# A change to a kernel

A Trainium2 kernel in raw Bass. Each change is traced through the code before it is run; then its result is given, and at the end why.

## The inputs

From the reference program:

~~~python
D_MODEL = 1024
BATCH = 1
SEQ = 1024
DEPTH = 2
DEC_BATCH = 1
DEC_SEQ = 32
PAST_LEN = 512
CHUNK = 64
QBLK = 128
PLE_DIM = 256
ROPE_THETA = 500000.0
EPS = 1e-6
NEG_INF = -1e30
A_HEADS = 8
A_DH = 64
A_WIDTH = A_HEADS * 2 * A_DH
A_ROT = A_DH // 4
B_HEADS = 16
B_DH = 64
B_WIDTH = B_HEADS * B_DH
N_A = (DEPTH + 1) // 2
N_B = DEPTH // 2
kernel_name = 'hybrid_diffattn_stickbreak_stream_step'
_drawn_inputs = setup_inputs
def setup_inputs(seed: int = 0) -> dict:
    key = jax.random.key(seed)
    ks = jax.random.split(key, 24)
    f32 = jnp.float32
    def nrm(k, shape, scale=1.0):
        return jax.random.normal(k, shape, f32) * scale
    return {
        'x_prompt': nrm(ks[0], (BATCH, SEQ, D_MODEL)),
        'x_sample': nrm(ks[1], (DEC_BATCH, DEC_SEQ, D_MODEL)),
        'cache_a_k': nrm(ks[2], (N_A, DEC_BATCH, PAST_LEN, A_HEADS, 2, A_DH)),
        'cache_a_v': nrm(ks[3], (N_A, DEC_BATCH, PAST_LEN, A_HEADS, 2 * A_DH)),
        'cache_b_k': nrm(ks[4], (N_B, DEC_BATCH, PAST_LEN, B_HEADS, B_DH)),
        'cache_b_v': nrm(ks[5], (N_B, DEC_BATCH, PAST_LEN, B_HEADS, B_DH)),
        'p_prompt': nrm(ks[6], (DEPTH, BATCH, SEQ, PLE_DIM)),
        'p_sample': nrm(ks[7], (DEPTH, DEC_BATCH, DEC_SEQ, PLE_DIM)),
        'a_norm_g': 1.0 + nrm(ks[8], (N_A, D_MODEL), 0.02),
        'a_w_in': nrm(ks[9], (N_A, D_MODEL, 4 * A_WIDTH), D_MODEL ** -0.5),
        'a_lam_q1': nrm(ks[10], (N_A, A_DH), 0.1),
        'a_lam_k1': nrm(ks[11], (N_A, A_DH), 0.1),
        'a_lam_q2': nrm(ks[12], (N_A, A_DH), 0.1),
        'a_lam_k2': nrm(ks[13], (N_A, A_DH), 0.1),
        'a_subln_g': 1.0 + nrm(ks[14], (N_A, 2 * A_DH), 0.02),
        'a_w_out': nrm(ks[15], (N_A, A_WIDTH, D_MODEL), A_WIDTH ** -0.5),
        'b_norm_g': 1.0 + nrm(ks[16], (N_B, D_MODEL), 0.02),
        'b_w_in': nrm(ks[17], (N_B, D_MODEL, 4 * B_WIDTH), D_MODEL ** -0.5),
        'b_w_out': nrm(ks[18], (N_B, B_WIDTH, D_MODEL), B_WIDTH ** -0.5),
        'ple_w_proj': nrm(ks[19], (DEPTH, PLE_DIM, D_MODEL), PLE_DIM ** -0.5),
        'ple_w_gate': nrm(ks[20], (DEPTH, D_MODEL, D_MODEL), D_MODEL ** -0.5),
        'final_norm_g': 1.0 + nrm(ks[21], (D_MODEL,), 0.02),
    }
def setup_inputs(seed=0):
    import zlib
    import numpy as np
    out = dict(_drawn_inputs(seed))
    spreads = {}
    factors = {'a_norm_g': 2.985,
     'a_lam_q1': 8.0,
     'a_subln_g': 7.198,
     'b_norm_g': 8.066,
     'final_norm_g': 7.545,
     'cache_a_v': 2.882,
     'cache_b_k': 2.742,
     'a_lam_q2': 3.006}
    for name, (base, spread) in spreads.items():
        noise = np.random.default_rng([zlib.crc32(name.encode()), seed]).standard_normal(out[name].shape)
        drawn = base * np.exp(spread * noise) if base else spread * noise
        out[name] = __import__('jax').numpy.asarray(drawn.astype(out[name].dtype))
    for name, factor in factors.items():
        out[name] = (out[name] * factor).astype(out[name].dtype)
    return out
~~~

## The kernel

This version passes the check below. Parts that the changes do not touch are left out, as marked.

~~~python
import math
from contextlib import ExitStack
import numpy as np
import concourse.bass as bass
from concourse import mybir
F32 = mybir.dt.float32
F32R = mybir.dt.float32r
ACT = mybir.ActivationFunctionType
ALU = mybir.AluOpType
AX = mybir.AxisListType
P = 128
D = 1024
KT = D // P
SEQ, DEC, PAST = 1024, 32, 512
ROWS = SEQ + DEC
NT = SEQ // P
PADDED = SEQ + P
GROUPS = D // P
DH = 64
STAGES = 4
PB = PAST // P
# ... lines 22 to 25 left out
QC = 512
# ... lines 27 to 29 left out
CHUNKS = [(0, QC), (QC, QC), (SEQ, DEC)]
TILES = [(t, P) for t in range(NT)] + [(NT, DEC)]
OUT_SLOTS = STAGES * QC // D
CREDIT = 1
class Count:
    def __init__(self, per, r):
        self.per, self.r, self.seen = per, r, {}
    def nth(self, x, k):
        return self.r * self.per[x] + k + CREDIT
    def before(self, x):
        return self.nth(x, 0)
    def all(self, x):
        return self.nth(x, self.per[x])
# ... lines 43 to 45 left out
def semaphores(nc, ctx, name, per):
    made = {x: nc.alloc_semaphore(f"{name}_{x}") for x in per}
    sems = list(made.values())
# ... lines 49 to 53 left out
def start_credits(eng, S):
    for sem in S.values():
        eng.sem_inc(sem, CREDIT)
def three(pe, out, a, b, start, stop, **kw):
    pairs = [(a[0], b[0]), (a[1], b[0]), (a[0], b[1])]
    for n, (x, y) in enumerate(pairs):
        last = pe.matmul(out, x, y, start=start and n == 0, stop=stop and n == 2, **kw)
    return last
def out_weights(h, part, k):
    return h[part][:, :, :].rearrange("p k n -> p (k n)")[:, k * D:(k + 1) * D]
def norm_phase(nc, top, name, x_in, gain, ident, h, w_in, stage):
    with ExitStack() as ctx:
        sb = lambda n, s, dt=F32: ctx.enter_context(nc.sbuf_tensor(f"{name}_{n}", s, dt))
# ... lines 67 to 74 left out
        per = {"gain": 16, "x_even": 16, "x_odd": 16, "sum": 2, "log": 2, "rstd": 2, "h": 2,
            "turned": 2, "high": 2, "low": 2, "staged": 16, "fill": 1}
        S = semaphores(nc, ctx, name, per)
# ... lines 78 to 94 left out
        def _(sp):
# ... lines 96 to 105 left out
        def _(act):
# ... lines 107 to 118 left out
            def high(at, t, u, n):
                act.wait_ge(S["turned"], at.nth("turned", u + 1))
                act.activation(h[0][:, :, bass.ds(t * P, n)], ps[:, u, :, 0:n], ACT.Copy).then_inc(S["high"], 1)
            rounds(act, statistics, high)
        @block.vector
        def _(dve):
# ... lines 125 to 127 left out
            def scale(at, t, u, n):
                dve.wait_ge(S["rstd"], at.nth("rstd", u + 1))
                if after_first(t):
                    dve.wait_ge(S["low"], at.nth("low", u - 1))
                dve.scalar_tensor_tensor(out=hn[0:n, u, :], in0=xt[0:n, u, :], scalar=rstd[0:n, u:u + 1],
                                         in1=gb[0:n, :], op0=ALU.mult, op1=ALU.mult).then_inc(S["h"], 1)
            def low(at, t, u, n):
                dve.wait_ge(S["high"], at.nth("high", u + 1))
                cols = bass.ds(t * P, n)
                dve.tensor_tensor(h[1][:, :, cols], ps[:, u, :, 0:n], h[0][:, :, cols].bitcast(F32),
                                  ALU.subtract).then_inc(S["low"], 1)
            dve.wait_ge(S["gain"], 16 + 1)
            rounds(dve, scale, low)
        @block.tensor
        def _(pe):
            def turn(at, t, u, n):
                pe.wait_ge(S["h"], at.nth("h", u + 1))
                if after_first(t):
                    pe.wait_ge(S["low"], at.nth("low", u - 1))
# ... lines 147 to 150 left out
def attention_layer(nc, top, name, h, w_in, k_past, v_past, k_out, v_out, o_dram, w_out, consts, stage, core):
    ident = consts["ident"]
    with ExitStack() as ctx:
        sb = lambda n, s, dt=F32: ctx.enter_context(nc.sbuf_tensor(f"{name}_{n}", s, dt))
        pb = lambda n, s: ctx.enter_context(nc.psum_tensor(f"{name}_{n}", s, F32))
        w = [sb("w_high", [P, KT, QC], F32R), sb("w_low", [P, KT, QC], F32R)]
        tok = sb("tok", [P, NT + 1, 3 * P])
        qk = [sb("qk_high", [P, 2, PADDED], F32R), sb("qk_low", [P, 2, PADDED], F32R)]
        kp = sb("kp", [P, PB, P])
        vp = sb("vp", [P, PB, P])
        kpt = [sb("kpt_high", [P, PAST], F32R), sb("kpt_low", [P, PAST], F32R)]
        gate = sb("gate", [P, ROWS])
        gtmp = sb("gtmp", [P, 2, QC])
        o = sb("o", [P, ROWS])
        pj = pb("pj", [P, 3, 512])
        acc = pb("acc", [P, 512])
        sc = pb("sc", [P, 4, 512])
        table = dict(past=32, w_high=KT, w_low=KT, tok_ready=9, pj_tok=9, turned=10, turned_high=10,
                     turned_low=10, tok_stored=64, g_ready=3, g_raw=3, g_clamped=3, g_exp=3, g_log=3,
# ... lines 170 to 173 left out
        table.update(out_high=0, out_low=0, **{f"out_loaded{k}": 0 for k in range(KT)})
        table.update(core.TABLE)
        S = semaphores(nc, ctx, name, table)
        rows_ready = core.ROWS
        B = dict(tok=tok, qk=qk, kpt=kpt, vp=vp, gate=gate, gtmp=gtmp, o=o, pj=pj, acc=acc, sc=sc,
# ... lines 179 to 187 left out
        def out_raw(k):
            slot = k % OUT_SLOTS
            return stage[:, :, :].rearrange("p s n -> p (s n)")[:, slot * D:(slot + 1) * D]
# ... lines 191 to 198 left out
        def _(sp):
# ... lines 200 to 203 left out
            def body(r, more):
# ... lines 205 to 216 left out
                else:
                    for k in range(KT):
                        if k == 0:
                            sp.wait_ge(S["w_low"], at.all("w_low"))
# ... lines 221 to 225 left out
                for c, (c0, cn) in enumerate(CHUNKS):
                    sp.wait_ge(S["o_ready"], at.next("o_ready"))
                    sp.dma_start(o_dram[bass.ds(r, 1), :, c0:c0 + cn].rearrange("o p n -> p (o n)"),
                                 o[:, c0:c0 + cn]).then_inc(S[f"o_stored{c}"], 16)
            def send_rows(r, at):
                sp.wait_ge(S[rows_ready], at.nth(rows_ready, 9))
                for n, out in ((1, k_out), (2, v_out)):
                    cols = slice(n * P, (n + 1) * P)
                    sp.dma_start(out[0:SEQ, bass.ds(r * P, P)].rearrange("(t p) f -> p t f", p=P),
                                 tok[:, 0:NT, cols]).then_inc(S["tok_stored"], 16)
                    sp.dma_start(out[SEQ:ROWS, bass.ds(r * P, P)],
# ... lines 237 to 241 left out
        def turned_bank(n):
            return (acc[:, :], sc[:, 3, :], sc[:, 1, :])[n % TURN_BANKS]
# ... lines 244 to 246 left out
        def _(act):
# ... lines 248 to 251 left out
            def body(r, more):
# ... lines 253 to 255 left out
                def turned_high(n):
                    act.wait_ge(S["turned"], at.next("turned"))
                    if n <= NT:
                        t, m = TILES[n]
                        out, src = qk[0][:, :, t * P:t * P + m], pair_of(n)[:, :, 0:m]
                    else:
                        out, src = kpt[0][:, :], turned_bank(n)
                    act.activation(out, src, ACT.Copy).then_inc(S["turned_high"], 1)
                def gate_raw(c):
                    c0, cn = CHUNKS[c]
                    act.wait_ge(S["g_ready"], at.next("g_ready"))
                    act.wait_ge(S["o_ready"], at.before("o_ready"))
                    act.activation(gate[:, c0:c0 + cn], pj[:, 2, 0:cn], ACT.Copy).then_inc(S["g_raw"], 1)
# ... lines 269 to 278 left out
                for t, n in TILES:
                    act.wait_ge(S["pj_tok"], at.next("pj_tok"))
                    act.activation(tok[0:n, t, 0:P], pj[0:n, t % 2, 0:P], ACT.Copy, scale=DH ** -0.5)
                    act.activation(tok[0:n, t, P:], pj[0:n, t % 2, P:3 * P], ACT.Copy).then_inc(S["tok_ready"], 1)
# ... lines 283 to 288 left out
                def next_weights(k):
                    if more:
                        if k == 0:
                            act.wait_ge(S["g_ready"], at.all("g_ready"))
                        split_w_high(act, r + 1, k)
                    else:
                        if k == 0:
                            act.wait_ge(S["g_ready"], at.all("g_ready"))
# ... lines 297 to 301 left out
        def _(dve):
# ... lines 303 to 305 left out
            dve.memset(qk[0][:, :, ROWS:].bitcast(F32), 0.0)
            dve.memset(qk[1][:, :, ROWS:].bitcast(F32), 0.0)
# ... lines 308 to 313 left out
            def body(r, more):
                at = Count(table, r)
                def turned_low(n):
                    dve.wait_ge(S["turned_high"], at.next("turned_high"))
                    if n <= NT:
                        t, m = TILES[n]
                        cols = slice(t * P, t * P + m)
                        out, sub, src = qk[1][:, :, cols], qk[0][:, :, cols], pair_of(n)[:, :, 0:m]
                    else:
                        out, sub, src = kpt[1][:, :], kpt[0][:, :], turned_bank(n)
                    dve.tensor_tensor(out, src, sub.bitcast(F32), ALU.subtract).then_inc(S["turned_low"], 1)
                def gate_clamp(c):
                    c0, cn = CHUNKS[c]
# ... lines 327 to 329 left out
                    dve.tensor_scalar(gtmp[:, c % 2, 0:cn], gate[:, c0:c0 + cn], -SOFT_MAX, None,
                                      ALU.max).then_inc(S["g_clamped"], 1)
                def gate_soft(c):
                    c0, cn = CHUNKS[c]
                    g = gtmp[:, c % 2, 0:cn]
                    dve.wait_ge(S["g_log"], at.next("g_log"))
                    dve.scalar_tensor_tensor(out=g, in0=gate[:, c0:c0 + cn], scalar=-1.0, in1=g, op0=ALU.mult,
                                             op1=ALU.max).then_inc(S["g_soft"], 1)
                for k in range(NT + 2):
                    turned_low(k)
# ... lines 340 to 349 left out
        def _(pool):
            pool.wait_ge(S["fill"], 1 + 1)
            def body(r, more):
                at = Count(table, r)
                def gate_product(c):
                    c0, cn = CHUNKS[c]
                    g = gate[:, c0:c0 + cn]
# ... lines 357 to 361 left out
        def _(pe):
            pe.wait_ge(S["fill"], 1 + 1)
            def body(r, more):
                at = Count(table, r)
                pe.wait_ge(S["w_low"], at.all("w_low"))
                pe.wait_ge(S[core.PJ_LEFT], at.before(core.PJ_LEFT))
                def project(t, n):
                    pe.wait_ge(S["tok_ready"], at.nth("tok_ready", t - 1))
                    rows = slice(t * P, t * P + n)
                    for k in range(KT):
                        last = three(pe, pj[0:n, t % 2, 0:3 * P], [x[:, k, rows] for x in h],
                                     [x[:, k, 0:3 * P] for x in w], k == 0, k == KT - 1)
                    last.then_inc(S["pj_tok"], 1)
                def turn(n):
                    if n == 0:
                        pe.wait_ge(S["o_ready"], at.before("o_ready"))
                    if n >= TURN_BANKS:
                        pe.wait_ge(S["turned_low"], at.nth("turned_low", n - TURN_BANKS + 1))
                    bank = turned_bank(n)
                    if n <= NT:
# ... lines 382 to 385 left out
                        for a in range(2):
                            last = pe.transpose(bank[:, a * P:a * P + m], tok[0:m, t, a * P:(a + 1) * P],
                                                ident[0:m, 0:m])
                    else:
                        pe.wait_ge(S["past"], at.nth("past", 32))
                        for b in range(PB):
                            last = pe.transpose(bank[:, b * P:(b + 1) * P], kp[:, b, :], ident[:, :])
# ... lines 393 to 397 left out
                def gate_project(c):
                    c0, cn = CHUNKS[c]
                    if c == 0:
                        pe.wait_ge(S[core.G_LEFT], at.before(core.G_LEFT))
                    else:
                        pe.wait_ge(S["g_raw"], at.nth("g_raw", c))
                    for k in range(KT):
                        last = three(pe, pj[:, 2, 0:cn], [x[:, k, 3 * P:] for x in w],
                                     [x[:, k, c0:c0 + cn] for x in h], k == 0, k == KT - 1)
                    last.then_inc(S["g_ready"], 1)
                turn(NT - 1)
                gate_project(0)
                turn(NT)
                turn(NT + 1)
                pe.wait_ge(S["tok_ready"], at.all("tok_ready"))
                core.tensor(pe, at, S, B, gate_project)
            groups(pe, body)
class DifferentialAttention:
    UNITS = [(qb * P, P, (qb + 1) * P) for qb in range(NT)] + [(SEQ, DEC, PAST + DEC)]
    CHUNK_END = {3: 0, 7: 1, 8: 2}
    GATE_AT = (0, 3, 4)
    ROWS, PJ_LEFT, G_LEFT = "rope", "moved", "rstd"
    TABLE = dict(rope=9, pool_link=9, scores=18, neg_max=18, probs=18, weights=9, w_turned=14, moved=14,
# ... lines 421 to 423 left out
    def memory(self, sb):
        return dict(p=([sb(f"p{u}0", [P, SEQ]) for u in range(3)], [sb(f"p{u}1", [P, SEQ]) for u in range(2)]),
                    wt=sb("wt", [P, NT, QC]), wt_sample=sb("wt_sample", [P, PB + 1, DEC]), mean=sb("mean", [P, P]), eps=sb("eps", [P, 1]),
# ... lines 427 to 431 left out
    def groups_of(self, u):
        if u == NT:
            return [(0, PB, P), (PB, 1, DEC)]
        return [(k, min(4, u + 1 - k), P) for k in range(0, u + 1, 4)]
    def scores_of(self, u, c, B):
        q0, n, nk = self.UNITS[u]
        first = self.bank_of(u) * 512
        return B["sc"][0:n, 2 * c:2 * c + 2, :].rearrange("p a n -> p (a n)")[:, first:first + nk]
# ... lines 440 to 443 left out
    def sums_bank(c, B):
        return B["sc"][:, 0, :] if c == 2 else B["acc"][:, :]
    @staticmethod
    def var_bank(c, B):
        return B["sc"][:, 1, :] if c == 2 else B["pj"][:, 2, :]
    def gpsimd(self, pool, at, S, B, gate_product):
        tok, ra = B["tok"], B["ra"]
        for t, n in TILES:
            pool.wait_ge(S["tok_ready"], at.next("tok_ready"))
            pool.wait_ge(S["rope"], at.nth("rope", t))
            x = tok[0:n, t, 0:2 * P].rearrange("p (c d) -> p c d", d=DH)
# ... lines 455 to 462 left out
    def tensor(self, pe, at, S, B, gate_project):
        sc, pj, acc, wt, p = B["sc"], B["pj"], B["acc"], B["wt"], B["p"]
        ring = [0]
        def score(u, c):
            q0, n, nk = self.UNITS[u]
            if u >= 4:
                pe.wait_ge(S["probs"], at.nth("probs", 2 * (u - 1) + c + 1))
            elif u >= 2:
                pe.wait_ge(S["probs"], at.nth("probs", 2 * (u - 2) + c + 1))
            else:
                pe.wait_ge(S["probs"], at.before("probs"))
                pe.wait_ge(S["turned_low"], at.nth("turned_low", NT + 1 if u else 1))
            if n < P:
                pe.sem_inc(S["pe_tick"], 1)
            f = slice(c * DH, (c + 1) * DH)
            keys = [([x[f, 0:PAST] for x in B["kpt"]], 0, PAST), ([x[f, 1, SEQ:ROWS] for x in B["qk"]], PAST, DEC)
                    ] if u == NT else [([x[f, 1, k:min(k + 512, nk)] for x in B["qk"]], k, min(512, nk - k))
                                       for k in range(0, nk, 512)]
            for rhs, k, kn in keys:
                last = three(pe, sc[0:n, 2 * c + self.bank_of(u) + k // 512, k % 512:k % 512 + kn],
                             [x[f, 0, q0:q0 + n] for x in B["qk"]], rhs, True, True)
            last.then_inc(S["scores"], 1)
        def turn_weights(u):
            q0, n, nk = self.UNITS[u]
            pe.wait_ge(S["weights"], at.nth("weights", u + 1))
            for k0, nb, rows in self.groups_of(u):
# ... lines 489 to 492 left out
                bank = pj[0:rows, ring[0] % 2, 0:nb * n].rearrange("p (b n) -> p b n", n=n)
                for b in range(nb):
                    k = (k0 + b) * P
                    last = pe.transpose(bank[:, b, :], p[0][u % 3][0:n, k:k + rows], B["ident"][0:n, 0:n])
                last.then_inc(S["w_turned"], 1)
                ring[0] += 1
        def values(c):
            c0, cn = CHUNKS[c]
            if c == 0:
                pe.wait_ge(S["turned_low"], at.all("turned_low"))
                pe.wait_ge(S["o_ready"], at.before("o_ready"))
            elif c == 1:
                pe.wait_ge(S["o_ready"], at.nth("o_ready", 1))
            else:
                pe.wait_ge(S["probs"], at.all("probs"))
            pe.wait_ge(S["moved"], at.nth("moved", sum(len(self.groups_of(u)) for u in range({0: 4, 1: 8, 2: 9}[c]))))
            out = self.sums_bank(c, B)
            if c == 2:
                for b in range(PB):
                    pe.matmul(out[:, 0:cn], B["vp"][:, b, :], B["wt_sample"][:, b, :], start=b == 0, stop=False)
                last = pe.matmul(out[:, 0:cn], B["tok"][0:DEC, NT, 2 * P:], B["wt_sample"][0:DEC, PB, :],
                                 start=False, stop=True)
            else:
                blocks = 4 * (c + 1)
                for b in range(blocks):
                    q = max(0, b * P - c0)
                    last = pe.matmul(out[:, q:], B["tok"][:, b, 2 * P:], wt[:, b, q:],
                                     start=b == 0, stop=b == blocks - 1)
            last.then_inc(S["pv"], 1)
        def variance(c):
            cn = CHUNKS[c][1]
            pe.wait_ge(S["squared"], at.next("squared"))
            if c == 0:
                pe.wait_ge(S["g_raw"], at.all("g_raw"))
            elif c == 1:
# ... lines 528 to 530 left out
        for u in range(NT + 1):
            for c in range(2):
                score(u, c)
            if u - 3 in self.CHUNK_END:
                values(self.CHUNK_END[u - 3])
            if u >= 2:
                turn_weights(u - 2)
            if u in self.GATE_AT[1:]:
                gate_project(self.GATE_AT.index(u))
# ... lines 540 to 542 left out
        values(1)
        turn_weights(NT)
        values(2)
        variance(1)
        variance(2)
    def scalar(self, act, at, S, B, next_weights, gate):
        p, sc, wt = B["p"], B["sc"], B["wt"]
        gate_raw, gate_log, gate_sigmoid = gate
        ring = [0]
        def probs(u, c):
            q0, n, nk = self.UNITS[u]
# ... lines 554 to 559 left out
        def move(u):
            q0, n, nk = self.UNITS[u]
            if u == 4:
                act.wait_ge(S["pv"], at.nth("pv", 1))
            off = q0 % QC
            for k0, nb, rows in self.groups_of(u):
                act.wait_ge(S["w_turned"], at.next("w_turned"))
                bank = B["pj"][0:rows, ring[0] % 2, 0:nb * n].rearrange("p (b n) -> p b n", n=n)
                out = B["wt_sample"][0:rows, k0:k0 + nb, :] if u == NT else wt[0:rows, k0:k0 + nb, off:off + n]
                act.activation(out, bank, ACT.Copy).then_inc(S["moved"], 1)
                ring[0] += 1
        def square(c):
            cn = CHUNKS[c][1]
            act.wait_ge(S["pv"], at.next("pv"))
            act.wait_ge(S["g_done"], at.all("g_done"))
            act.activation(B["gtmp"][:, c % 2, 0:cn], self.sums_bank(c, B)[:, 0:cn], ACT.Square).then_inc(S["squared"], 1)
        def norm(c):
            c0, cn = CHUNKS[c]
            act.wait_ge(S["var"], at.next("var"))
            act.wait_ge(S[f"o_stored{c}"], at.before(f"o_stored{c}"))
            r = B["o"][:, c0:c0 + cn]
# ... lines 581 to 583 left out
        for u in range(NT + 1):
# ... lines 585 to 588 left out
                probs(u, c)
            if 2 <= u < NT:
                move(u - 2)
            if u - 2 in self.GATE_AT:
                gate_sigmoid(self.GATE_AT.index(u - 2))
            if u - 1 in self.GATE_AT:
                gate_log(self.GATE_AT.index(u - 1))
            if u in self.GATE_AT[1:]:
                gate_raw(self.GATE_AT.index(u))
            if u in (5, 6):
                next_weights(2 * (u - 5))
                next_weights(2 * (u - 5) + 1)
            if u == NT:
                for k in range(4, KT):
                    next_weights(k)
            if u == 6:
                square(0)
            if u == 7:
                norm(0)
        square(1)
        move(NT)
        square(2)
        norm(1)
        norm(2)
    def vector(self, dve, at, S, B, next_weights, gate):
        sc, p, mx, nm, sums = B["sc"], B["p"], B["mx"], B["nm"], B["sums"]
        def maxima(u, c):
            q0, n, nk = self.UNITS[u]
            dve.wait_ge(S["scores"], at.next("scores"))
            s = self.scores_of(u, c, B)
            if u < NT:
                dve.memset(s[0:CHUNK, nk - CHUNK:nk], NEG).then_inc(S["dve_link"], 1)
                dve.wait_ge(S["dve_link"], at.next("dve_link"))
            dve.reduce_max(mx[0:n, u % 2, c:c + 1], s, AX.X).then_inc(S["dve_link"], 1)
            dve.wait_ge(S["dve_link"], at.next("dve_link"))
            dve.tensor_scalar(nm[0:n, u % 2, c:c + 1], mx[0:n, u % 2, c:c + 1], -1.0, None, ALU.mult).then_inc(S["neg_max"], 1)
        def combine(u):
            q0, n, nk = self.UNITS[u]
            dve.wait_ge(S["probs"], at.next("probs"))
            dve.wait_ge(S["probs"], at.next("probs"))
            s, a, b = sums[0:n, u % 2], p[0][u % 3][0:n, 0:nk], p[1][u % 2][0:n, 0:nk]
            dve.reciprocal(s, s).then_inc(S["dve_link"], 1)
            dve.wait_ge(S["dve_link"], at.next("dve_link"))
            dve.tensor_scalar(s[:, 1:2], s[:, 1:2], self.neg_lam[0:n, 0:1], None, ALU.mult).then_inc(S["dve_link"], 1)
            dve.wait_ge(S["dve_link"], at.next("dve_link"))
            dve.tensor_scalar(b, b, s[:, 1:2], None, ALU.mult).then_inc(S["dve_link"], 1)
            dve.wait_ge(S["dve_link"], at.next("dve_link"))
            dve.scalar_tensor_tensor(out=a, in0=a, scalar=s[:, 0:1], in1=b, op0=ALU.mult, op1=ALU.add).then_inc(S["weights"], 1)
        def finish(c):
            c0, cn = CHUNKS[c]
            out = B["o"][:, c0:c0 + cn]
            dve.wait_ge(S["rstd"], at.next("rstd"))
            dve.wait_ge(S["g_done"], at.nth("g_done", c + 1))
            dve.tensor_tensor(out, self.sums_bank(c, B)[:, 0:cn], out, ALU.mult).then_inc(S["dve_link"], 1)
            dve.wait_ge(S["dve_link"], at.next("dve_link"))
            dve.scalar_tensor_tensor(out=out, in0=out, scalar=self.gain[:, 0:1],
                                            in1=B["gate"][:, c0:c0 + cn], op0=ALU.mult, op1=ALU.mult).then_inc(S["o_ready"], 1)
        gate_clamp, gate_soft = gate
        for u in range(NT + 1):
            if u == NT:
                combine(u - 1)
                finish(0)
            for c in range(2):
                maxima(u, c)
            if 1 <= u < NT:
                combine(u - 1)
            if u - 2 in self.GATE_AT:
                gate_soft(self.GATE_AT.index(u - 2))
            if u - 1 in self.GATE_AT:
                gate_clamp(self.GATE_AT.index(u - 1))
            if u == 6:
                next_weights(0)
                next_weights(1)
        for k in range(2, 6):
            next_weights(k)
        combine(NT)
        next_weights(KT - 2)
        next_weights(KT - 1)
        finish(1)
        finish(2)
# ... lines 669 to 675 stand in the diff
    SN = SB * DEC
    ROWS, PJ_LEFT, G_LEFT = "tok_ready", "pv", "g_raw"
    DIAG = sum(c < 2 and b >= 4 * c for c, b, _ in UNITS)
    TABLE = dict(z=N, clamped=N, exp=N, log=N, soft=N, after=N, a=N, running=24 - 4, r_zero=2, dve_link=DIAG + 5)
    def __init__(self, masks):
        self.masks = masks
    def memory(self, sb):
        return dict(m=[sb(f"m{i}", [P, QC]) for i in range(3)], s=[sb(f"s{i}", [P, QC]) for i in range(4)],
                    a=[sb(f"a{i}", [P, QC]) for i in range(4)], r=sb("r", [P, 2, 2, QC]),
                    rs=sb("rs", [P, 2, PB, DEC]), hide=sb("hide", [P, P], F32R),
                    unit=sb("unit", [P, P], F32R))
    def prepare(self, dve, B):
        dve.tensor_scalar(B["hide"][:, :], self.masks["strict"][:, :], -1.0, -NEG, ALU.add, ALU.mult)
        dve.tensor_copy(B["unit"][:, :], B["ident"][:, :])
    def span(self, s):
        c, b, hd = self.UNITS[s]
        q = max(0, b * P - c * QC)
        return q, QC - q, b >= 4 * c
    def views(self, s, B):
        if self.UNITS[s][0] == 2:
            first = s % self.SLOTS
            assert first + 1 < self.SLOTS
# ... lines 698 to 704 stand in the diff
        return sum(self.UNITS[x][0] < 2 and self.UNITS[x][1] > 0 for x in range(s))
# ... lines 706 to 732 stand in the diff
            slot, _, sp, _ = self.views(s, B)
            add = dict(start=False, stop=True, skip_group_check=True)
            pe.wait_ge(S["soft"], at.nth("soft", s + 1))
            if c == 2:
                for hd in range(2):
                    pe.matmul(slot[:, hd, PB * DEC:], B["unit"][:, :], B["hide"][:, 0:DEC], **add)
                    pe.matmul(slot[:, hd, 0:PB * DEC], ones[:, :], B["rs"][:, hd].rearrange("p b n -> p (b n)"), **add)
                    last = pe.matmul(slot[:, hd, :], tri[:, :], sp[:, hd, :], **add)
            else:
                q, n, masked = self.span(s)
                if masked:
                    pe.matmul(slot[:, 0:P], B["unit"][:, :], B["hide"][:, :], **add)
                if b < 4 * c + 3:
                    pe.wait_ge(S["running"], at.nth("running", self.running_before(s - 1)))
                    pe.matmul(slot, ones[:, :], B["r"][:, c, hd, q:], **add)
                last = pe.matmul(slot, tri[:, :], sp, **add)
            last.then_inc(S["after"], 1)
        def values(s):
            c, b, hd = self.UNITS[s]
            a = B["a"][s % 4]
            pe.wait_ge(S["a"], at.nth("a", s + 1))
            if s in (0, self.last_of(0) + 1, self.last_of(1) + 1):
                if c == 0:
                    pe.wait_ge(S["turned_low"], at.all("turned_low"))
                    pe.wait_ge(S["o_ready"], at.before("o_ready"))
                else:
                    pe.wait_ge(S["o_ready"], at.nth("o_ready", c))
            if c == 2:
                for b in range(self.SB):
                    for hd in range(2):
                        f = slice(hd * DH, (hd + 1) * DH)
                        v = B["vp"][:, b, f] if b < PB else B["tok"][:, NT, 2 * P + hd * DH:2 * P + (hd + 1) * DH]
                        col = hd * self.SN + b * DEC
                        last = pe.matmul(acc[f, 0:DEC], v, a[:, col:col + DEC], start=b == 0,
                                         stop=b == PB, skip_group_check=True)
            else:
                q = self.span(s)[0]
                f = slice(hd * DH, (hd + 1) * DH)
                last = pe.matmul(acc[f, q:], B["tok"][:, b, 2 * P + hd * DH:2 * P + (hd + 1) * DH], a[:, q:],
# ... lines 772 to 786 stand in the diff
            if s < self.N:
                m = self.views(s, B)[1]
                act.wait_ge(S["clamped"], at.next("clamped"))
                act.activation(m, m, ACT.Exp).then_inc(S["exp"], 1)
                act.wait_ge(S["exp"], at.next("exp"))
                act.activation(m, m, ACT.Ln, bias=1.0).then_inc(S["log"], 1)
            if s >= 2:
                j = s - 2
                slot, _, _, a = self.views(j, B)
                act.wait_ge(S["after"], at.next("after"))
                act.activation(a, slot, ACT.Exp).then_inc(S["a"], 1)
            if s - 1 in self.GATE_AT:
                gate_raw(self.GATE_AT.index(s - 1))
            if s - 3 in self.GATE_AT:
                gate_log(self.GATE_AT.index(s - 3))
            if s - 5 in self.GATE_AT:
                gate_sigmoid(self.GATE_AT.index(s - 5))
            if s in self.WEIGHTS_AT:
                next_weights(self.WEIGHTS_AT.index(s))
    def vector(self, dve, at, S, B, next_weights, gate):
        strict, strict_sample = self.masks["strict"], self.masks["strict_sample"]
        gate_clamp, gate_soft = gate
        dve.wait_ge(S["running"], at.before("running"))
        dve.wait_ge(S["after"], at.before("after"))
        for c in range(2):
            dve.memset(B["r"][:, c, :, :], 0.0).then_inc(S["r_zero"], 1)
        def softplus(s):
            c = self.UNITS[s][0]
            masked = c == 2 or self.span(s)[2]
            slot, m, sp, _ = self.views(s, B)
            dve.wait_ge(S["log"], at.next("log"))
            if s >= 4:
                dve.wait_ge(S["after"], at.nth("after", s - 3))
                dve.wait_ge(S["running"], at.nth("running", self.running_before(s - 3)))
            ins = dve.tensor_tensor(sp, slot, m, ALU.max)
            if not masked:
                ins.then_inc(S["soft"], 1)
            elif c < 2:
                ins.then_inc(S["dve_link"], 1)
                dve.wait_ge(S["dve_link"], at.next("dve_link"))
                dve.tensor_tensor(sp[:, 0:P], sp[:, 0:P], strict[:, :], ALU.mult).then_inc(S["soft"], 1)
            else:
                ins.then_inc(S["dve_link"], 1)
                dve.wait_ge(S["dve_link"], at.next("dve_link"))
                new = sp[:, :, PB * DEC:]
                dve.tensor_tensor(new, new, strict_sample[:, :, :], ALU.mult).then_inc(S["dve_link"], 1)
                dve.wait_ge(S["dve_link"], at.next("dve_link"))
                rs = B["rs"]
                dve.tensor_copy(rs[:, :, PB - 1, :], new).then_inc(S["dve_link"], 1)
                dve.wait_ge(S["dve_link"], at.next("dve_link"))
                for b in reversed(range(PB - 1)):
                    ins = dve.tensor_tensor(rs[:, :, b, :], rs[:, :, b + 1, :], sp[:, :, (b + 1) * DEC:(b + 2) * DEC],
                                            ALU.add)
                    if b:
                        ins.then_inc(S["dve_link"], 1)
                        dve.wait_ge(S["dve_link"], at.next("dve_link"))
                    else:
                        ins.then_inc(S["soft"], 1)
        def finish(c):
            c0, cn = CHUNKS[c]
            dve.wait_ge(S["pv"], at.next("pv"))
            dve.wait_ge(S["g_done"], at.nth("g_done", c + 1))
            dve.wait_ge(S[f"o_stored{c}"], at.before(f"o_stored{c}"))
            dve.tensor_tensor(B["o"][:, c0:c0 + cn], B["acc"][:, 0:cn], B["gate"][:, c0:c0 + cn], ALU.mult).then_inc(S["o_ready"], 1)
        for s in range(self.N + 4):
            if s < self.N:
                slot, m, _, _ = self.views(s, B)
                dve.wait_ge(S["z"], at.next("z"))
                if s >= 3:
                    dve.wait_ge(S["soft"], at.nth("soft", s - 2))
                else:
                    dve.wait_ge(S["soft"], at.before("soft"))
                dve.tensor_scalar(m, slot, SOFT_MAX, None, ALU.min).then_inc(S["clamped"], 1)
            if 1 <= s <= self.N:
                softplus(s - 1)
            for c in range(3):
                if s - 3 == self.last_of(c):
                    finish(c)
            if s - 2 in self.GATE_AT:
                gate_clamp(self.GATE_AT.index(s - 2))
            if s - 4 in self.GATE_AT:
                gate_soft(self.GATE_AT.index(s - 4))
            if s - 1 in self.WEIGHTS_AT:
                next_weights(self.WEIGHTS_AT.index(s - 1))
    def gpsimd(self, pool, at, S, B, gate_product):
        pool.wait_ge(S["r_zero"], at.all("r_zero"))
        for s, (c, b, hd) in enumerate(self.UNITS):
            if c < 2 and b > 0:
                q = self.span(s)[0]
                pool.wait_ge(S["soft"], at.nth("soft", s + 1))
                pool.wait_ge(S["after"], at.nth("after", s + 1))
                r = B["r"][:, c, hd, q:]
                pool.tensor_tensor(r, r, B["s"][s % 4][:, q:], ALU.add).then_inc(S["running"], 1)
            if s - 5 in self.GATE_AT:
                gate_product(self.GATE_AT.index(s - 5))
def mix_phase(nc, top, name, x_in, x_out, o_dram, p_in, w_gate, w_proj, ident, h,
              final_gain=None):
    with ExitStack() as ctx:
        sb = lambda n, s, dt=F32: ctx.enter_context(nc.sbuf_tensor(f"{name}_{n}", s, dt))
        pb = lambda n, s: ctx.enter_context(nc.psum_tensor(f"{name}_{n}", s, F32))
# ... lines 887 to 906 left out
        S = semaphores(nc, ctx, name, per)
# ... lines 908 to 916 left out
        def _(sp):
# ... lines 918 to 933 left out
            for k, src in enumerate(blocks):
# ... lines 935 to 947 left out
        def _(act):
# ... lines 949 to 1015 left out
        def _(dve):
# ... lines 1017 to 1075 left out
        def _(pe):
            def product(out, n, parts, weights, blocks, split_first=None):
                for half in range(2):
                    for k in range(blocks):
                        if split_first is not None and half == 0:
                            pe.wait_ge(S["w_low"], split_first + k + 1 + 1)
                        last = three(pe, out[0:n, half, :], [x[:, k, 0:n] for x in parts],
# ... lines 1083 to 1119 left out
def start_phase(nc, top, tables, lams, sub_gain, neg_lam, gain):
    lam_init = 0.8 - 0.6 * math.exp(-0.3 * 0)
    with ExitStack() as ctx:
        sb = lambda n, s: ctx.enter_context(nc.sbuf_tensor(f"lam_{n}", s, F32))
        rows, prod, dots = sb("rows", [P, 4, DH]), sb("prod", [P, 2, DH]), sb("dots", [P, 2])
# ... lines 1125 to 1128 left out
        def _(sp):
            for n, row in enumerate(lams):
                sp.dma_start(rows[:, n, :], row.to_broadcast([P, DH])).then_inc(loaded, 16)
# ... lines 1132 to 1136 left out
        def _(act):
# ... lines 1138 to 1141 left out
        def _(dve):
# ... lines 1143 to 1149 left out
def build(nc, A, out):
    y, ak, av, bk, bv = out
    top = ExitStack()
    with top:
        internal = lambda n, s: nc.dram_tensor(n, s, F32, kind="Internal").ap()
        x_mid = internal("x_mid", (ROWS, D))
        o_dram = internal("o_t", (GROUPS, P, ROWS))
# ... lines 1157 to 1159 left out
        h = [top.enter_context(nc.sbuf_tensor(f"h_{n}", [P, KT, ROWS], F32R)) for n in ("high", "low")]
        with ExitStack() as a:
            sb = lambda n, s: a.enter_context(nc.sbuf_tensor(n, s, F32))
# ... lines 1163 to 1168 left out
            stage = sb("stage_a", [P, STAGES, QC])
# ... lines 1170 to 1174 left out
        with ExitStack() as b:
            stage = b.enter_context(nc.sbuf_tensor("stage_b", [P, STAGES, QC], F32))
# ... lines 1177 to 1181 left out
def constants():
    half, theta = DH // 8, 500000.0
    inv = np.float32(theta) ** (-np.arange(half, dtype=np.float32) * np.float32(2.0) / np.float32(DH // 4))
    pos = np.zeros(PADDED, np.float32)
    pos[:SEQ] = np.arange(SEQ)
    pos[SEQ:ROWS] = PAST + np.arange(DEC)
# ... lines 1188 to 1196 left out
def kernel(**inputs):
# ... lines 1198 to 1217 left out
    out = [nc.dram_tensor(f"out_{n}", (ROWS, D), F32, kind="ExternalOutput").ap() for n in names]
# ... lines 1219 to 1221 left out
    p_, s_ = slice(0, SEQ), slice(SEQ, ROWS)
    shape = {"ak": (8, 2, DH), "av": (8, 2 * DH), "bk": (16, DH), "bv": (16, DH)}
    cut = lambda arr, n, rows: arr[rows].reshape(1, 1, -1, *shape[n])
    return (y[p_].reshape(1, SEQ, D), y[s_].reshape(1, DEC, D),
            cut(ak, "ak", p_), cut(av, "av", p_), cut(bk, "bk", p_), cut(bv, "bv", p_),
            cut(ak, "ak", s_), cut(av, "av", s_), cut(bk, "bk", s_), cut(bv, "bv", s_))
~~~

## The check

Each version is built for the chip and then run in the instruction-level simulator with its race detector on. The run must end, and the outputs must be finite and agree with the reference within bounds. A version can fail by a data race, a semaphore race, a deadlock, NaN or inf, wrong values, a read of memory that it has not written, or a refusal by the build. The simulator fills memory that was never written with NaN and refuses most reads of bytes that still belong to an earlier tile.

## Change 1, to the kernel above

~~~diff
--- before.py
+++ after.py
@@ -669,7 +669,8 @@
 class StickBreaking:
     UNITS = [(c, b, hd) for c in range(2) for b in reversed(range(4 * (c + 1))) for hd in range(2)] + [(2, 0, 0)]
     N = len(UNITS)
-    SLOTS = 4
+    PAIRS = N // 2
+    SLOTS = 6
     GATE_AT = (-2, 1, 5)
     WEIGHTS_AT = range(7, 7 + 2 * KT, 2)
     SB = PB + 1
@@ -698,7 +699,10 @@
             wide = lambda x: x[:, 0:2 * self.SN].rearrange("p (h n) -> p h n", h=2)
             return B["sc"][:, first:first + 2, 0:self.SN], wide(B["m"][s % 3]), wide(B["s"][s % 4]), wide(B["a"][s % 4])
         q, n, _ = self.span(s)
-        return tuple(x[:, q:q + n] for x in (B["sc"][:, s % self.SLOTS, :], B["m"][s % 3], B["s"][s % 4], B["a"][s % 4]))
+        return tuple(x[:, q:q + n] for x in (self.bank(s, B), B["m"][s % 3], B["s"][s % 4], B["a"][s % 4]))
+    def bank(self, s, B):
+        slot = s % self.SLOTS
+        return B["sc"][:, slot, :] if slot < 4 else B["pj"][:, slot - 4, :]
     def last_of(self, c):
         return max(s for s, x in enumerate(self.UNITS) if x[0] == c)
     def running_before(self, s):
@@ -706,27 +710,34 @@
     def tensor(self, pe, at, S, B, gate_project):
         sc, acc, qk = B["sc"], B["acc"], B["qk"]
         tri, ones = self.masks["neg_tri"], self.masks["neg_ones"]
-        def scores(s):
-            c, b, hd = self.UNITS[s]
-            slot = sc[:, s % self.SLOTS, :]
+        def scores(i):
+            s = 2 * i
+            c, b, _ = self.UNITS[s]
+            q = self.span(s)[0]
             if s >= self.SLOTS:
-                pe.wait_ge(S["a"], at.nth("a", s - self.SLOTS + 1 + (c == 2)))
+                pe.wait_ge(S["a"], at.nth("a", s + 2 - self.SLOTS))
             else:
                 pe.wait_ge(S["a"], at.before("a"))
-                pe.wait_ge(S["turned_low"], at.nth("turned_low", NT + 1 if s else 4))
-            if c == 2:
-                for b in range(self.SB):
-                    for hd in range(2):
-                        f = slice(hd * DH, (hd + 1) * DH)
-                        keys = [x[f, b * P:(b + 1) * P] for x in B["kpt"]] if b < PB else [x[f, 1, SEQ:] for x in qk]
-                        last = three(pe, self.views(s, B)[0][:, hd, b * DEC:(b + 1) * DEC], keys,
-                                     [x[f, 0, SEQ:ROWS] for x in qk], b == 0, True, skip_group_check=True)
-            else:
-                q, n, _ = self.span(s)
-                f = slice(hd * DH, (hd + 1) * DH)
-                c0 = c * QC
-                last = three(pe, slot[:, q:], [x[f, 1, b * P:(b + 1) * P] for x in qk],
-                             [x[f, 0, c0 + q:c0 + QC] for x in qk], True, True, skip_group_check=True)
+                pe.wait_ge(S["tok_ready"], at.all("tok_ready"))
+                pe.wait_ge(S["turned_low"], at.nth("turned_low", NT + 1))
+            high, low = qk
+            for n, (x, y) in enumerate(((high, high), (low, high), (high, low))):
+                for hd in range(2):
+                    f = slice(hd * DH, (hd + 1) * DH)
+                    last = pe.matmul(self.bank(s + hd, B)[:, q:], x[f, 1, b * P:(b + 1) * P],
+                                     y[f, 0, c * QC + q:(c + 1) * QC], start=n == 0, stop=n == 2,
+                                     skip_group_check=True)
+                    if n == 2:
+                        last.then_inc(S["z"], 1)
+        def sample_scores():
+            s = self.N - 1
+            pe.wait_ge(S["a"], at.nth("a", s - self.SLOTS + 2))
+            for b in range(self.SB):
+                for hd in range(2):
+                    f = slice(hd * DH, (hd + 1) * DH)
+                    keys = [x[f, b * P:(b + 1) * P] for x in B["kpt"]] if b < PB else [x[f, 1, SEQ:] for x in qk]
+                    last = three(pe, self.views(s, B)[0][:, hd, b * DEC:(b + 1) * DEC], keys,
+                                 [x[f, 0, SEQ:ROWS] for x in qk], b == 0, True, skip_group_check=True)
             last.then_inc(S["z"], 1)
         def after(s):
             c, b, hd = self.UNITS[s]
@@ -772,15 +783,20 @@
                                  start=b == 4 * c + 3, stop=b == 0, skip_group_check=True)
             if s == self.last_of(c):
                 last.then_inc(S["pv"], 1)
-        for s in range(self.N + 3):
-            if s < self.N:
-                scores(s)
-            if 2 <= s < self.N + 2:
-                after(s - 2)
-            if s >= 3:
-                values(s - 3)
-            if s in self.GATE_AT:
-                gate_project(self.GATE_AT.index(s))
+        for i in range(self.PAIRS + 3):
+            if i < self.PAIRS:
+                scores(i)
+            elif i == self.PAIRS:
+                sample_scores()
+            for s in range(2 * i - 2, 2 * i):
+                if 0 <= s < self.N:
+                    after(s)
+            for s in range(2 * i - 4, 2 * i - 2):
+                if 0 <= s < self.N:
+                    values(s)
+            for s in range(2 * i, 2 * i + 2):
+                if s in self.GATE_AT:
+                    gate_project(self.GATE_AT.index(s))
     def scalar(self, act, at, S, B, next_weights, gate):
         gate_raw, gate_log, gate_sigmoid = gate
         for s in range(self.N + 2):
~~~

### Trace

1. The diff, in its order:
   - `SLOTS` goes from 4 to 6, and `PAIRS = N // 2` is new.
   - `views` takes its bank from the new `bank`: slots 0-3 are `sc` banks, slots 4 and 5 are `pj[:, 0, :]` and `pj[:, 1, :]`.
   - `scores` now takes a pair, interleaves both heads, and changes its waits on `a`, `tok_ready` and `turned_low`. It increments `z` per head.
   - The sample unit moves to `sample_scores`.
   - The PE loop runs over pairs and reorders `after`, `values` and `gate_project`.

2. Counts. `UNITS` has 8 units for chunk 0, 16 for chunk 1 and one sample, so `N` = 25 and `PAIRS` = 12. Pair i covers units 2i and 2i+1, which are the same c and b with hd 0 and 1, so one `q` serves both. `z` gets 2 increments from each of 12 pairs and one from `sample_scores`. That is 25, as `z=N` says. `after` runs for i=1 (units 0,1) up to i=13 (unit 24, with 25 cut by `s < self.N`). `values` runs for i=2 (units 0,1) up to i=14 (unit 24). The loop ends at i=14, so every unit is served once.

3. Slot reuse. For s >= 6 the wait is `at.nth("a", s + 2 - self.SLOTS)`.
   - Units 6,7 wait for 2 finished exponentials (units 0,1), the former owners of slots 0,1.
   - Units 10,11 wait for 6, which covers 4,5 in `pj`.
   - Units 22,23 wait for 18, which covers 16,17.
   - The sample has 24 % 6 = 0, so it takes `sc` banks 0,1, last held by units 18,19. Its wait is 24-6+2 = 20, exactly units 0..19.
   - The assert is 1 < 6.

   DVE reads each slot in the clamp and in `softplus`. Those precede `soft`, which PE awaits in `after`, which precedes `a`. No reader is left over.

4. Are `pj` banks 0 and 1 free when unit 4 writes? Their earlier users are `project` and the ACT copies ending in `tok_ready`. `pe.wait_ge(S["tok_ready"], at.all("tok_ready"))` stands both before `core.tensor` and in `scores`. `gate_project` uses only `pj[:, 2, ...]`, another 2 KiB bank, read by `gate_raw`. In the next group `project` writes `pj` again, after `PJ_LEFT = "pv"` from before. The third `pv` comes from `values(24)`, behind `at.nth("a", 25)`, so units 22,23 in `pj` have been read. Closed.

5. Are the `sc` banks free of transposes at the start? `turned_bank` lists `acc`, `sc` 3 and `sc` 1, taken modulo `TURN_BANKS`. That constant's definition is left out; the three-entry tuple points to 3. Then turn 7 uses bank 3, turn 8 uses bank 1 and turn 9 uses `acc`. `scores` waits for `turned_low` 9, covering turns 0..8. Before, unit 3 was issued after `after(0)`, which waited on `soft` and so indirectly on turn 9. Now units 2,3 are issued before any `after`, so that hidden cover is gone. With three banks turn 9 lies in `acc`, where it is needed only by `values(0)`, which waits `at.all("turned_low")`. `kpt` is used at i=12, long after that wait. Tile 8 of `qk` is covered by the count 9. The printed tuple closes this.

6. Product and accumulation bits. The order (high,high), (low,high), (high,low) is the same as in `three`, with keys first. Each head has `start` at n=0 and `stop` at n=2. A start clears bits over its whole bank, so could head 1's start erase head 0's? The heads sit in banks 2i%6 and 2i%6+1, never the same one. Head 0 reads partitions 0-63 and head 1 reads 64-127, which are different row tiles. The Trainium skill's PSUM page forbids different row tiles in one bank at once; here each row tile has its own bank. Matmuls complete in program order (TensorE page), so `z` on head 0's third product covers all its parts. DVE may then read that bank while head 1's product writes the other. Closed.

7. Later accumulation by `after` uses `start=False` on columns from `q`, and `views` slices the same bank at the same `q`. All 128 output partitions and those columns were written by the pair, so the bits are set and the product adds. `unit`, `tri` and `ones` are unchanged. `pj` operands are seen only by PE, DVE and ACT; Pool still reads only `r` and `s`.

8. Does the wait graph still move? `after(2i-1)` at trip i needs `softplus(2i-1)`, which DVE reaches at s=2i after `z` of unit 2i. `scores(i)` is issued before it, so that `z` comes.
   - Trip 0: scores 0,1, then `gate_project(1)`, which needs `g_raw` 1. Its source `gate_raw(0)` is in left-out lines, but its `g_ready` comes from `gate_project(0)` before the core.
   - Trip 1: scores 2,3, then `after(0)` and `after(1)`. DVE s=2 has `z` 3. `gate_raw(1)` follows on ACT at s=2.
   - Trip 2: `after(2)`, `after(3)`, `values(0)`, `values(1)`, then `gate_project(2)` with `g_raw` 2 available.
   - Trip 12: `after(23)` needs DVE s=24, hence the sample's `z`, and `sample_scores` was issued just before; its own `a` 20 needs only ACT s=21.

9. Chunk boundary. `finish(0)` is at DVE s=10 after `softplus(9)`, and waits `pv` from `values(7)` in trip 5. Trip 5 first runs `after(9)`, whose `soft` 10 is already signalled by then. `values(7)` needs `a` 8, from ACT s=9, available. Trip 6 then has `after(11)` at DVE s=12, past `finish(0)`, and `values(8)` waits `o_ready` 1. `finish(1)` at s=26 needs `values(23)` in trip 13, behind `after(24)`, whose `soft` comes at s=25. `values(24)` in trip 14 follows `finish(1)`. No cycle.

10. SBUF rings.
    - `a[j % 4]`: ACT writes it after `after(j)`. For j=2i-2 and 2i-1, `values(j-4)` lies in trip i-1, before `after(j)`, so the old reader is done.
    - `s[s % 4]` is still guarded by `after` and `running` counts, and `m[s % 3]` by `soft`.
    - `r`: `after(s)` waits for additions through s-2. Pool adds unit s only after `after(s)`, and the other head has its own slice.

    All close.

11. Names: `bank` reads `B["pj"]`, which is in the dict; `high, low = qk` leaves `qk` for `sample_scores`. `PAIRS` follows `N` in the class. No memory grows.

12. Weighing: no fault found. The riskiest new access is units 4,5 writing `pj` banks 0 and 1, closed by the `tok_ready` wait on entry and by `values(24)`'s wait on `a` on exit. Next is unit 3 in `sc` bank 3 before turn 9 drains, closed by the three-entry `turned_bank`. The forecast is a pass.

Verdict before the run: it passes the check (chance of passing: 91 in 100).

### Result

The version passed the check. It also gave the right result on a Trainium2 chip.

## Why change 1 passed

A near version failed with a data race:

~~~text
PsumBankConflict: PSUM bank conflict (core 0): Activation READ(lb_sc) and the earlier PE WRITE(lb_sc) both use PSUM bank 5, partitions 0-31, and nothing orders them: the earlier instruction is PE instruction #5114 and engine Activation is only synchronized with PE instructions through #5104.
Prior Instruction I-6748 :  PE Matmult out=[dt.float32@lb_sc_set+896:[[2048, 128], [1, 128]]] in=[dt.float32r@lb_qk_low_set+147840:[[2304, 64], [1, 128]], dt.float32r@lb_qk_high_set+148992:[[2304, 64], [1, 128]]] start_tensor_calc=False stop_tensor_calc=True tile_size=(64, 128) tile_position=(64, 0)  update:S[lb_z]++1
[cut]
~~~

From that version to this one:

~~~diff
--- before.py
+++ after.py
@@ -720,5 +720,5 @@
                 pe.wait_ge(S["a"], at.before("a"))
                 pe.wait_ge(S["tok_ready"], at.all("tok_ready"))
-                pe.wait_ge(S["turned_low"], at.nth("turned_low", NT + 1 if s else 4))
+                pe.wait_ge(S["turned_low"], at.nth("turned_low", NT + 1))
             high, low = qk
             for n, (x, y) in enumerate(((high, high), (low, high), (high, low))):
~~~

The likeliest place to break was the first pair of scores. `scores(0)` now writes units 0 and 1 together, into `sc` banks 0 and 1. `turned_bank` gives turn 8 `sc[:, 1, :]`, and ACT's `turned_high` and DVE's `turned_low` still read it. `pe.wait_ge(S["turned_low"], at.nth("turned_low", NT + 1))` waits for nine turns, 0 to 8, so bank 1 is drained.

The near version waited for only four turns when `s` was 0, and for a pair that wait also covers unit 1. The message's PE write starts at 896 = 512 + 384: `sc` bank 1, q = 384, tile position (64, 0), update of `lb_z`. That is unit 1's third product. The message does not name the ACT read; likely it is `turned_high(8)`. Turn 9's wait had already secured turns 0 to 6, so turn 5, also in bank 1, was done. From #5104, four transposes of turn 9 and six score products make #5114, which fits.

Before the change, unit 1 had its own wait for nine, and only unit 0, in bank 0, used four. The count comes from the code. That two engines may not be in one bank and quadrant at once comes from the Trainium skill's PSUM page and the message. The near version on a chip: not run.

The trace in hindsight. The forecast was right. Step 5 decided it: `turned_low` 9 covers turns 0 to 8, hence turn 8 in `sc` bank 1. It rested on the left-out `TURN_BANKS`; the near message supports three, since turns reach `sc` bank 1 only through the third entry. Step 12 ranked unit 3 in bank 3 and the `pj` banks highest and did not name unit 1 against turn 8, where the near version broke.

Step 7 is false in "Pool still reads only `r` and `s`": `gate_product` also takes `g = gate[:, c0:c0 + cn]`, an SBUF tensor, so its PSUM conclusion stands. Step 8 rested on left-out lines for `gate_raw(0)`. The simulator pass settles that doubt and the deadlock doubts there; the chip run also gave the right result.

To carry over. When units that had separate waits are issued as one pair, check that the shared wait covers the strictest member: for each PSUM bank the pair writes, find the last earlier tile in it and the count that proves both of its readers finished.
